# A change to a kernel

A Trainium2 kernel in raw Bass. Each change is traced through the code before it is run; then its result is given, and at the end why.

## The inputs

From the reference program:

~~~python
D_MODEL = 1024
BATCH = 1
SEQ = 512
DEPTH = 1
CHUNK = 64
POOL_WINDOWS = (2, 4, 8, 16)
POOL_GROUPS = len(POOL_WINDOWS)
D_POOL = D_MODEL // 2
POOL_GC = D_POOL // POOL_GROUPS
RWKV_HEAD = 64
D_RWKV = D_MODEL
RWKV_HEADS = D_RWKV // RWKV_HEAD
D_DECAY_LORA = 64
D_AAA_LORA = 64
D_GATE_LORA = 160
D_FF = 4 * D_MODEL
N_BRANCH = 2
D_SHIFTED = 3 * D_RWKV + D_DECAY_LORA + D_AAA_LORA + D_GATE_LORA
D_IN = D_POOL + D_SHIFTED + N_BRANCH * D_MODEL
SHIFT_SPLITS = (D_RWKV, 2 * D_RWKV, 3 * D_RWKV, 3 * D_RWKV + D_DECAY_LORA,
                3 * D_RWKV + D_DECAY_LORA + D_AAA_LORA)
ALPHA = (2 * DEPTH) ** 0.25
BETA = (8 * DEPTH) ** -0.25
LN_EPS = 1e-5
GN_EPS = 64e-5
kernel_name = "hybrid_pool_rwkv7_adaln_deepnorm"
_drawn_inputs = setup_inputs
def setup_inputs(seed: int = 0) -> dict:
    key = jax.random.key(seed)
    ks = jax.random.split(key, 28)
    L = DEPTH
    def nrm(k, shape, scale):
        return jax.random.normal(k, shape, jnp.float32) * scale
    return {
        "x": nrm(ks[0], (BATCH, SEQ, D_MODEL), 1.0),
        "c": nrm(ks[1], (BATCH, D_MODEL), 1.0),
        "w_ada": nrm(ks[2], (L, D_MODEL, 6 * D_MODEL), 0.5 * D_MODEL ** -0.5),
        "b_ada": nrm(ks[3], (L, 6 * D_MODEL), 0.02),
        "w_in": nrm(ks[4], (L, D_MODEL, D_IN), D_MODEL ** -0.5),
        "mu_shift": jax.random.uniform(ks[5], (L, D_SHIFTED), jnp.float32),
        "pool_mix": nrm(ks[6], (L, POOL_GROUPS, POOL_GC, POOL_GC), POOL_GC ** -0.5),
        "pool_scale": 1.0 + nrm(ks[7], (L, D_POOL), 0.1),
        "w_pool_up": nrm(ks[8], (L, D_POOL, D_MODEL), D_POOL ** -0.5),
        "w0": jax.random.uniform(ks[9], (L, D_RWKV), jnp.float32, -4.0, 1.0),
        "w_decay_up": nrm(ks[10], (L, D_DECAY_LORA, D_RWKV), 0.5 * D_DECAY_LORA ** -0.5),
        "a0": nrm(ks[11], (L, D_RWKV), 0.5),
        "w_aaa_up": nrm(ks[12], (L, D_AAA_LORA, D_RWKV), 0.5 * D_AAA_LORA ** -0.5),
        "w_gate_up": nrm(ks[13], (L, D_GATE_LORA, D_RWKV), D_GATE_LORA ** -0.5),
        "k_k": 0.85 + nrm(ks[14], (L, D_RWKV), 0.05),
        "k_a": 1.0 + nrm(ks[15], (L, D_RWKV), 0.05),
        "r_k": nrm(ks[16], (L, RWKV_HEADS, RWKV_HEAD), 0.1),
        "gn_g": 1.0 + nrm(ks[17], (L, D_RWKV), 0.05),
        "gn_b": nrm(ks[18], (L, D_RWKV), 0.02),
        "w_rwkv_up": nrm(ks[19], (L, D_RWKV, D_MODEL), D_RWKV ** -0.5),
        "w_out": nrm(ks[20], (L, D_MODEL, D_MODEL), BETA * D_MODEL ** -0.5),
        "ln1_g": 1.0 + nrm(ks[21], (L, D_MODEL), 0.05),
        "ln1_b": nrm(ks[22], (L, D_MODEL), 0.02),
        "w_ff1": nrm(ks[23], (L, D_MODEL, D_FF), D_MODEL ** -0.5),
        "w_ff2": nrm(ks[24], (L, D_FF, D_MODEL), BETA * D_FF ** -0.5),
        "ln2_g": 1.0 + nrm(ks[25], (L, D_MODEL), 0.05),
        "ln2_b": nrm(ks[26], (L, D_MODEL), 0.02),
    }
def setup_inputs(seed=0):
    import zlib
    import numpy as np
    out = dict(_drawn_inputs(seed))
    spreads = {}
    factors = {'w_decay_up': 5.059,
     'k_k': 8.0,
     'k_a': 5.424,
     'gn_g': 7.825,
     'gn_b': 28.394,
     'ln1_b': 2.713,
     'ln2_b': 2.806,
     'pool_scale': 3.348}
    for name, (base, spread) in spreads.items():
        noise = np.random.default_rng([zlib.crc32(name.encode()), seed]).standard_normal(out[name].shape)
        drawn = base * np.exp(spread * noise) if base else spread * noise
        out[name] = __import__('jax').numpy.asarray(drawn.astype(out[name].dtype))
    for name, factor in factors.items():
        out[name] = (out[name] * factor).astype(out[name].dtype)
    return out
~~~

## The kernel

This version passes the check below. Parts that the changes do not touch are left out, as marked.

~~~python
import itertools
from contextlib import ExitStack
import concourse.bass as bass
from concourse import mybir
P = 128
ALU = mybir.AluOpType
ACT = mybir.ActivationFunctionType
AX_X = mybir.AxisListType.X
F32 = mybir.dt.float32
F32R = mybir.dt.float32r
def build(nc, x, c, w_ada, b_ada, w_in, mu_shift, pool_mix, pool_scale, w_pool_up, w0, w_decay_up, a0,
          w_aaa_up, w_gate_up, k_k, k_a, r_k, gn_g, gn_b, w_rwkv_up, w_out, ln1_g, ln1_b, w_ff1, w_ff2,
          ln2_g, ln2_b, out):
    S, D = x.shape[1], x.shape[2]
    KT = D // P
    TB = S // P
    H = r_k.shape[1]
    N = r_k.shape[2]
    PAIRS = H * N // P
    C = 64
    NCH = S // C
    DP = pool_scale.shape[1]
    DW, DG = w_decay_up.shape[1], w_gate_up.shape[1]
    DG1 = DG - P
    COL_R = DP
    COL_K, COL_V = COL_R + D, COL_R + 2 * D
    COL_WA = COL_R + 3 * D
    COL_G0 = COL_WA + 2 * DW
    COL_G1 = COL_G0 + P
    EXPM = float(2.718281828459045 ** -0.5)
    ALPHA = 2.0 ** 0.25
    GN_EPS, LN_EPS = 64e-5, 1e-5
    SHIFT_TAIL = COL_G1 + DG1 - DP - 26 * P
    rows1 = dict(b_ada=0, mu=48, w0=74, a0=82, k_k=90, k_a=98, r_k=106, gn_g=114)
    rows2 = dict(gn_b=0, pool_scale=8, ln1_g=12, ln1_b=20, ln2_g=28, ln2_b=36, mu_tail=44)
    ctx = ExitStack()
    with ctx:
        def sb(name, shape, dt=F32):
            return ctx.enter_context(nc.sbuf_tensor(name, shape, dt))
        def same_place(*made):
            with ExitStack() as over:
                return [over.enter_context(nc.sbuf_tensor(*one)) for one in made]
        sems = {}
        def sem(name):
            if name not in sems:
                sems[name] = ctx.enter_context(nc.semaphore(name))
            return sems[name]
        xrows, res = same_place(("xrows", [P, TB, D], F32), ("res", [P, KT, S], F32))
        xt2, = same_place(("xt2", [P, TB, D], F32))
        h_hi, h_lo = sb("h_hi", [P, KT, S], F32R), sb("h_lo", [P, KT, S], F32R)
        y_lo, = same_place(("y_lo", [P, KT, S], F32R))
        h2_hi, = same_place(("h2_hi", [P, KT, S], F32R))
        y = sb("y", [P, KT, S])
        RING = 2
        w_raw = [sb(f"w_raw{s}", [P, KT, P]) for s in range(RING)]
        w_hi = [sb(f"w_hi{s}", [P, KT, P], F32R) for s in range(RING)]
        w_lo = [sb(f"w_lo{s}", [P, KT, P], F32R) for s in range(RING)]
        ln_rows, = same_place(("ln_rows", [P, 2, D], F32))
        G = sb("G", [P, KT, S])
        xr, t4, rk, xk = (G[:, 2 * m:2 * m + 2, :] for m in range(4))
        w_t1, = same_place(("w_t1", [P, KT, P], F32))
        aa, t1 = sb("aa", [P, S]), sb("t1", [P, S])
        left, = same_place(("left", [P, 2, S], F32))
        sg, t5 = sb("sg", [P, S]), sb("t5", [P, S])
        t2, t3 = sb("t2", [P, S]), sb("t3", [P, S])
# ... lines 66 to 72 stand in the diff
        ident = sb("ident", [P, P])
        ones_all = sb("ones_all", [P, P])
        ones_col = sb("ones_col", [P, 1])
        ones_head = sb("ones_head", [P, P])
        ones_pair = sb("ones_pair", [P, 2])
        mLT = sb("mLT", [P, C])
        mKR, zero_one = sb("mKR", [P, 2, C]), sb("zero_one", [P, 2, C])
        norms, inverse = sb("norms", [P, 2 * TB]), sb("inverse", [P, 2 * TB])
        params = sb("params", [P, 2 * P])
        derived = sb("derived", [P, 96])
        mod = sb("mod", [P, 48])
        OMM, OMKA, HW0, HA0, CCOL, CS, HKA = 0, 27, 35, 43, 51, 59, 67
        rec = sb("rec", [P, 16])
        gn = sb("gn", [P, 4, 16])
        DC = [sb(f"DC{s}", [P, 2, 2, NCH // 2]) for s in range(2)]
        wk = ExitStack()
        def quad_tile(name):
            return wk.enter_context(nc.sbuf_tensor(name, [P, 2, NCH, C], F32))
        b1, b2, b3, b4, b5, b6, b7, c1, c2, c3, c4, c5, c6, c7, c8, At, Bt, Kt, Rt = range(19)
        NT = 19
        BPT = 2 * NCH
        IB = NT * BPT
        Q = wk.enter_context(nc.sbuf_tensor("Q", [P, IB + 1, C], F32))
        identS = Q[:, IB, :]
        O = quad_tile("O")
        xvb = [quad_tile(f"xvb{s}") for s in range(2)]
        aa_odd = wk.enter_context(nc.sbuf_tensor("aa_odd", [P, S], F32))
        wk.close()
        st = ExitStack()
        NADA = 10
        def stb(name, shape, dt=F32):
            return st.enter_context(nc.sbuf_tensor(name, shape, dt))
        xtok = stb("xtok", [P, TB, D])
        ptab = stb("ptab", [P, 2, P])
        ada = [stb(f"ada{s}", [P, D]) for s in range(NADA)]
        acc = stb("acc", [P, 2, D])
        hf = [stb(f"hf{s}", [P, S]) for s in range(4)]
        crow = stb("crow", [KT, P])
        st.close()
        GP = DP // P
        h2_lo, = same_place(("h2_lo", [P, KT, S], F32R))
        y_hi = sb("y_hi", [P, KT, S], F32R)
        right_odd, = same_place(("right_odd", [P, S], F32))
        gate1 = sb("gate1", [P, D])
        w_hi.append(sb("w_hi2", [P, KT, P], F32R))
        w_lo.append(sb("w_lo2", [P, KT, P], F32R))
        w_raw.append(sb("w_raw4", [P, KT, P]))
        lnv, = same_place(("lnv", [P, S], F32))
        w_raw.append(sb("w_raw5", [P, KT, P]))
        *more, hi3, lo3 = same_place(("w_raw6", [P, KT, P], F32), ("w_raw7", [P, KT, P], F32), ("w_hi3", [P, KT, P], F32R), ("w_lo3", [P, KT, P], F32R))
        w_raw += [*more, w_t1]
        w_hi.append(hi3)
        w_lo.append(lo3)
        mp_hi, mp_lo = sb("mp_hi", [P, GP, S], F32R), sb("mp_lo", [P, GP, S], F32R)
        wmix, = same_place(("wmix", [P, GP, P], F32))
        a_hi, a_lo, a_sum = same_place(("a_hi", [P, 7, 2, S // 2], F32R), ("a_lo", [P, 7, 2, S // 2], F32R), ("a_sum", [P, 4, S // 2], F32))
        mix_hi, mix_lo = sb("mix_hi", [P, KT, S], F32R), sb("mix_lo", [P, KT, S], F32R)
        small = sb("small", [P, 64])
        stat = sb("stat", [P, 2 * TB, 6])
        b_low = [ctx.enter_context(nc.psum_tensor(f"bank{b}", [P, 512], F32)) for b in range(2)]
        pset = [ctx.enter_context(nc.psum_tensor(f"set{s}", [P, 2, 512], F32)) for s in range(3)]
        bank = [b_low[0][:, :], b_low[1][:, :]] + [pset[b // 2][:, b % 2, :] for b in range(6)]
        def in_bank(k):
            return bank[6 + k] if k < 2 else bank[k % 2]
        def halves(ap):
            return ap.rearrange("p (a t) -> p a t", a=2)
        def right(n):
            return (t2, right_odd)[n % 2][:, :]
        def h2_f32(f):
            return (t2[:, :], t3[:, :], left[:, 0, :], left[:, 1, :])[f % 4]
        def flat(t):
            return t[:, :, :, :].rearrange("p g c t -> p g (c t)")
        def of_q(t, q):
            return t[:, q, :, :].rearrange("p c t -> p (c t)")
        def blocks16(t):
            return t[:, :, :, :].rearrange("p g c t -> p (g c) t")
        HC = NCH // 2
        def block_of(t, g, c):
# ... lines 151 to 155 left out
        def by_half(t, rows=slice(0, P)):
            return Q[rows, t * BPT:(t + 1) * BPT, :].rearrange("p (h g c) v -> p g h (c v)", h=2, g=2)
        def one_g(t, g, rows=slice(0, P)):
            return by_half(t, rows)[:, g, :, :]
# ... lines 160 to 165 left out
        def psum_flat(s):
            return pset[s][:, :, :].rearrange("p g (h x) -> p g h x", h=2)
        def psum16(s):
            return pset[s][:, :, :].rearrange("p g (c v) -> p (g c) v", v=C)
        def psum_pair(s):
            return pset[s][:, :, :].rearrange("p g (c n v) -> p n (g c) v", n=2, v=C)
# ... lines 172 to 177 left out
        PE_ORDER = ["TB", "TK", "O", "BR0", "BR1", "lora0", "mod", "AT0", "AT1", "TV", "AD0", "AD1", "A2T", "norm0", "A4", "A4T",
                    "D1", "KR0", "KR1", "A8T", "D2", "W0", "inv0", "bonus", "D", "lora1", "K", "HD0", "HD1", "yT", "norm1", "gate",
# ... lines 180 to 184 left out
        def runs(name, it):
            if name in ("O", "mod", "yT", "gate"):
# ... lines 187 to 192 left out
        def set_of(name):
            return PE_ORDER.index(name) % 3
# ... lines 195 to 201 left out
        def wait_set_free(eng, name, it):
            at = made_at[name, it] - 2
            while at >= 0 and set_of(pe_items[at][0]) != set_of(name):
# ... lines 205 to 212 left out
            elif prev == "gate":
# ... lines 214 to 230 left out
        chunk_cols = [(COL_WA, P), (COL_G0, P), (COL_G1, DG1)]
# ... lines 232 to 236 left out
        COL_GP = COL_G1 + DG1
# ... lines 238 to 288 left out
        before, seen = [], {}
# ... lines 290 to 313 left out
        def first_chunk(it):
            return 5 + 6 * (it + 1)
        def landing(it, s):
            at = {1: -1, 3: 0, 9: 1} if it == QUADS else {1: -1, 7: 0, 9: 1, 16: 2, 18: 3, 21: 4}
            if it < 0:
                at = {0: -2, **at}
            return first_chunk(it) + at[s] if s in at else None
        def splitting(it, s):
            at = {1: 1, 3: 2, 9: 3} if it == QUADS else {1: 1, 7: 2, 9: 3, 14: 4, 18: 5, 21: 6}
            if it < 0:
                at = {0: 0, **at}
            return first_chunk(it) + at[s] if s in at else None
        def projected(k):
            n, m = (k - 3) // 6, (k - 3) % 6
            q = (0, 0, 1, 1, 0, 1)[m]
            if m in (0, 2):
                return xk[:, q, :], 8 + 2 * n + q, n, q
            if m in (1, 3):
                return xr[:, q, :], 2 * n + q, n, q
            return of_q(xvb[n % 2], q), 16 + 2 * n + q, n, q
        POOL_STEPS = {}
        for g, at in enumerate(((2, 3), (4, 5, 7), (8, 9, 10, 11), (12, 13, 14, 15, 16))):
            for step, s in enumerate(at):
                POOL_STEPS[QUADS - 1, s] = (g, step)
        block = ctx.enter_context(nc.Block())
        def col(idx, rows=P):
            return params[0:rows, idx:idx + 1]
        def der(idx, rows=P):
            return derived[0:rows, idx:idx + 1]
        def cut_to(k, tile):
            src = srcs[k]
            return tile[:, :, :] if src is None else tile[:, 0:src.shape[1], 0:src.shape[2]]
        def raw_part(k):
            return cut_to(k, w_raw[raw_of[k]])
        def part_of(k, buf):
            return cut_to(k, buf[slot_of(k)])
        def two_by(tile):
            return tile[:, :, :].rearrange("p k n -> p (k n)").rearrange("p (i f) -> p i f", i=2)
        def load_chunk(sp, k):
            if raw_before[k] is not None:
                sp.wait_ge(sem("lo_ready"), raw_before[k] + 1)
            if raw_of[k] == 7:
                sp.wait_ge(sem("w_used"), K_PU[KT - 1] + 1)
            sp.dma_start(raw_part(k), srcs[k]).then_inc(sem(f"w_in{raw_of[k]}"), 16)
        LAST_FORM = dict(B11="T2", B12="T3", B21="T4", B22="B22")
        def load_out(sp, o):
            z, at = o // 4, o % 4
            if o >= 3:
                sp.wait_ge(sem("lo_ready"), K_OUT + o - 3 + 1)
            src = w_out[0, 2 * P * at:2 * P * (at + 1), z * S:(z + 1) * S].rearrange("(i p) f -> p i f", p=P)
            sp.dma_start(two_by(w_raw[3 + o % 3]), src).then_inc(sem(f"w_in{3 + o % 3}"), 16)
        def load_quarter(sp, u, name):
            raw, i, z = QUARTERS[name]
            if u:
                wait_low(sp, 4 + FORMS.index(LAST_FORM[name]), u - 1)
                if name == "B11":
                    sp.wait_ge(sem("summed"), NSUM * u)
            elif name == "B22":
                sp.wait_ge(sem("w_used"), K_PU[KT - 1] + 1)
            else:
                sp.wait_ge(sem("lo_ready"), K_OUT + {"B11": 6, "B12": 7, "B21": 5}[name] + 1)
            src = w_ff2[0, (4 * u + 2 * i) * P:(4 * u + 2 * i + 2) * P, z * S:(z + 1) * S].rearrange("(i p) f -> p i f", p=P)
            sp.dma_start(two_by(w_raw[raw]), src).then_inc(sem(f"w_in{raw}"), 16)
        PRODUCTS = ((0, 4), (2, 0), (5, 4), (4, 6), (1, 4), (6, 6), (3, 4))
        OPENS = (True, True, False, True, False, False, False)
        FREED_BY = (6, None, 0, 5, 2, 3, 4)
        READ_INTO = ((0, 0), (0, 0), (0, 1), (2, 1), (2, 1), (0, 1), (2, 0))
        FIRST_READ = (0, 2, 3, 6)
        OUT_BANKS = ((4, 5, 0, 1), (2, 3, 6, 7))
        SUMS = ("T1", "T3", "T2", "T4")
        NSUM = len(SUMS)
        A_READY = ((1, 3), (2, 4), (5, 7), (5, 7), (6, 8), (6, 8), (6, 8))
        def lup_next(sp, n):
            for q in range(2):
                if n >= 1:
                    wait_made(sp, f"lora{q}", n - 2)
                cols = slice((2 * n + q) * P, (2 * n + q + 1) * P)
                sp.dma_start(lup[0:DW, q, 0, :], w_decay_up[0, :, cols]).then_inc(sem("lup_in"), 16)
                sp.dma_start(lup[DW:P, q, 0, :], w_aaa_up[0, :, cols]).then_inc(sem("lup_in"), 16)
        def gup_next(sp, n):
            if n >= 1:
                wait_made(sp, "gate", n)
# ... lines 396 to 402 stand in the diff
        def wait_low(eng, m, unit, units=0):
            if m in LO_BY_DVE and (unit or m > 3):
                eng.wait_ge(sem("lo_by_dve"), units * 5 + (5 * unit + m - 3))
            elif unit == 0 and m < 4:
                eng.wait_ge(sem("lo_ready"), K_FF + m + 1)
            elif m < 4:
                eng.wait_ge(sem("lo_ready"), units * 6 + (K_FF + 4 + 6 * (unit - 1) + 4 + m + 1))
            else:
                eng.wait_ge(sem("lo_ready"), units * 6 + (K_FF + 4 + 6 * unit + m - 7 + 1))
        def loop_link(eng, counts, q, per, step):
            base, seen = {name: counts.get(name, 0) for name in per}, {}
            def link(ins, name=None):
                name = name or step
                seen[name] = seen.get(name, 0) + 1
                ins.then_inc(sem(name), 1)
                eng.wait_ge(sem(name), q * per[name] + (base[name] + seen[name]))
            return link
        def rounds_done(counts, per, rounds):
            for name, n in per.items():
                counts[name] = counts.get(name, 0) + n * rounds
        @block.sync
        def _(sp):
            def prow(ap):
                return ap.rearrange("o (r f) -> (o r) f", f=P)
            rows = [(0, rows1["b_ada"], prow(b_ada)), (0, rows1["mu"], prow(mu_shift[:, 0:26 * P])), (0, rows1["w0"], prow(w0)),
                    (0, rows1["a0"], prow(a0)), (0, rows1["k_k"], prow(k_k)), (0, rows1["k_a"], prow(k_a)),
                    (0, rows1["r_k"], r_k.rearrange("o (r h) n -> (o r) (h n)", h=2)), (0, rows1["gn_g"], prow(gn_g)),
                    (1, rows2["gn_b"], prow(gn_b)), (1, rows2["pool_scale"], prow(pool_scale)), (1, rows2["ln1_g"], prow(ln1_g)),
                    (1, rows2["ln1_b"], prow(ln1_b)), (1, rows2["ln2_g"], prow(ln2_g)), (1, rows2["ln2_b"], prow(ln2_b)),
                    (1, rows2["mu_tail"], mu_shift[:, 26 * P:26 * P + DG1])]
            for q in range(2 * KT):
                sec, kt = (1, 0)[q // KT], q % KT
                if q >= NADA:
                    sp.wait_ge(sem("ada_used"), q - NADA + 1)
                if q == 2:
                    sp.wait_ge(sem("ptab_zero"), 1)
                if 2 <= q < 2 + len(rows):
                    tab, at, src = rows[q - 2]
                    sp.dma_start(ptab[at:at + src.shape[0], tab, 0:src.shape[1]], src).then_inc(sem("params_in"), 16)
                sp.dma_start(ada[q % NADA][:, :], w_ada[0, kt * P:(kt + 1) * P, sec * D:(sec + 1) * D]).then_inc(sem(f"ada_in{q % NADA}"), 16)
                if q == KT - 1:
                    for j in range(TB):
                        sp.dma_start(xtok[:, j, :], x[0, j * P:(j + 1) * P, :]).then_inc(sem("x_in"), 16)
            for tab, at, src in rows[2 * KT - 2:]:
                sp.dma_start(ptab[at:at + src.shape[0], tab, 0:src.shape[1]], src).then_inc(sem("params_in"), 16)
            for k in range(RING):
# ... lines 449 to 454 stand in the diff
                    lup_next(sp, n)
                if k == first_chunk(n - 1) and 1 <= n - 2 < QUADS:
                    gup_next(sp, n - 2)
                load_chunk(sp, k)
            for k in (K_UP, K_UP + 1):
                load_chunk(sp, k)
            sp.wait_ge(sem("y_ready"), QUADS)
            for g in range(GP):
                sp.dma_start(wmix[:, g, :], pool_mix[0, g]).then_inc(sem("wmix_in"), 16)
            load_chunk(sp, K_UP + 2)
            for o in range(2):
                load_out(sp, o)
            for k in range(K_UP + 3, K_PU[0] + 3):
                load_chunk(sp, k)
            sp.wait_ge(sem("mp_ready"), GP)
            load_out(sp, 2)
            for k in range(K_PU[0] + 3, K_PU[KT - 1] + 1):
                load_chunk(sp, k)
            for o in range(3, 6):
                load_out(sp, o)
            for m in (2, 0):
                load_chunk(sp, K_FF + m)
            load_out(sp, 6)
            load_chunk(sp, K_FF + 1)
            load_out(sp, 7)
            load_chunk(sp, K_FF + 3)
            load_quarter(sp, 0, "B22")
            sp.wait_ge(sem("pu_taken"), KT)
            for at, src in enumerate((ln2_g, ln2_b)):
                sp.dma_start(ln_rows[:, at, :], src.to_broadcast([P, D])).then_inc(sem("rows_in"), 16)
            for name in ("B21", "B11", "B12"):
                load_quarter(sp, 0, name)
            for u in range(1, NU):
                for m in range(4):
                    wait_low(sp, m, u - 1)
                    sp.dma_start(w_raw[CHUNK_RAW[m]][:, :, :], w_cols(w_ff1, (4 * u + m) * P)).then_inc(sem(f"w_in{CHUNK_RAW[m]}"), 16)
                for name in ("B11", "B12", "B22", "B21"):
                    load_quarter(sp, u, name)
            for j in (0, 2, 3, 1):
                sp.wait_ge(sem(f"out_ready{j}"), 1)
                sp.dma_start(out[0, j * P:(j + 1) * P, :], xt2[:, j, :]).then_inc(sem("stored"), 16)
            sp.wait_ge(sem("stored"), 16 * TB)
        @block.gpsimd
        def _(pool):
            counts = {}
            def link(ins, name=None):
                key = name or "pool_step"
                counts[key] = counts.get(key, 0) + 1
                ins.then_inc(sem(key), 1)
                pool.wait_ge(sem(key), counts[key])
            link(pool.memset(ptab[:, :, :], 0.0), "ptab_zero")
            link(pool.memset(ident[:, :], 0.0))
            link(pool.affine_select(out=ident[:, :], in_=ident[:, :], compare_op=ALU.not_equal, fill=1.0, base=0,
                                    pattern=[[-1, P]], channel_multiplier=1), "ident_ready")
            def keep_where(m, base, pattern, sign):
                v = m if len(pattern) == 1 else m.rearrange("p (b t) -> p b t", t=pattern[1][1])
                link(pool.affine_select(out=v, in_=v, compare_op=ALU.is_ge, fill=0.0, base=base, pattern=pattern,
                                        channel_multiplier=sign))
            def diagonal_blocks(m, size, width):
                keep_where(m, 0, [[-size, width // size], [0, size]], 1)
                keep_where(m, size - 1, [[size, width // size], [0, size]], -1)
            link(pool.memset(ones_col[:, :], 1.0), "ones_ready")
            for m in (mBR[:, :, :], mAT[:, :, :], mKR[:, :, :], mLT[:, :], ones_head[:, :]):
                link(pool.memset(m, 1.0))
            link(pool.memset(identS, 0.0))
            link(pool.memset(zero_one[:, :, :], 0.0))
            link(pool.memset(ones_pair[:, :], 0.0))
            link(pool.memset(ones_all[:, :], 1.0 / D))
            for t in range(16):
                link(pool.memset(rec[:, t:t + 1], 1.0 / (t + 1)))
            for z in range(2):
                half = slice(z * C, (z + 1) * C)
                link(pool.memset(ones_pair[half, z:z + 1], 1.0))
                diagonal_blocks(mBR[half, 0, :], 16, C)
                keep_where(mBR[half, 0, :], -1, [[1, C]], -1)
                keep_where(mBR[half, 1, :], 0, [[1, C]], -1)
                diagonal_blocks(mAT[half, 0, :], 16, C)
                keep_where(mAT[half, 0, :], -1, [[-1, C]], 1)
                keep_where(mLT[half, :], -1, [[16, C // 16], [0, 16]], -1)
# ... lines 534 to 608 left out
        def _(act):
# ... lines 610 to 630 left out
            def shift_first(k, dst, mucol, rows=P):
                act.wait_ge(sem("w_used"), k + 1)
                link(act.activation(dst, in_bank(k)[0:rows, :], ACT.Copy, scale=der(OMM + mucol, rows)), "kept")
# ... lines 634 to 641 left out
            for k, (dst, mucol, rows) in enumerate(((xwa, 24, P), (xg0, 25, P), (xg1, 26, DG1))):
                shift_first(k, dst[0:rows, :], mucol, rows)
# ... lines 644 to 647 left out
                else:
                    link(act.activation(dst[0:rows, :], dst[0:rows, :], ACT.Tanh, scale=0.5), "lora_act")
            def keep(tile, name, it):
                wait_made(act, name, it)
                link(act.activation(by_half(tile), psum_flat(set_of(name)), ACT.Copy), "act_kept")
                assert counts["act_kept"] == len(BY_ACT) * it + BY_ACT.index(name) + 1
            def keep_pair(x, z, name, it):
                wait_made(act, name, it)
                link(act.activation(two_halves(x, z, int(name[2])), psum_pair(set_of(name)), ACT.Copy), "act_kept")
                assert counts["act_kept"] == len(BY_ACT) * it + BY_ACT.index(name) + 1
            def keep_first(tile, h, it):
                wait_made(act, f"BR{h}", it)
                wait_kept(act, f"BR{h}", it)
                link(act.activation(one_half(tile, h), psum_pair(set_of(f"BR{h}"))[:, 0], ACT.Copy), "act_kept")
# ... lines 662 to 670 left out
            def lora_tanh(it, q):
# ... lines 672 to 677 left out
                ps = pset[set_of(f"lora{q}")]
                link(act.activation(sg[:, :], ps[:, 0, :], ACT.Tanh, bias=der(HW0 + m), scale=0.5), "lora_taken")
                link(act.activation((aa, aa_odd)[q][:, :], ps[:, 1, :], ACT.Tanh, bias=der(HA0 + m), scale=0.5), "lora_taken")
            def norm_root(it, q):
# ... lines 682 to 685 left out
                link(act.activation(norms[:, :], pset[set_of(f"norm{q}")][:, 0, 0:2 * TB], ACT.Sqrt), "norm_taken")
# ... lines 687 to 726 left out
            def slot(it, s):
# ... lines 728 to 760 left out
                if s == 4:
                    if work:
                        wait_kept(act, "AT1", it)
                        flip(lambda p, q: one_g(c2, q, slice(N * p, N * p + N)), lambda p, q: one_g(c1, p, slice(C * q, C * q + C)), "a_flipped")
# ... lines 765 to 793 left out
                if s == 10 and it == QUADS:
                    act.wait_ge(sem("gate_spread"), 1)
                    link(act.activation(gate1[:, :], pset[set_of("gate")][:, :, :].rearrange("p g t -> p (g t)"), ACT.Copy, scale=0.5), "gate_row")
# ... lines 797 to 804 left out
                if tail and s == 13:
# ... lines 806 to 808 left out
                    for q in range(2):
                        m = 2 * (it - 1) + q
                        link(act.activation(y[:, m, :], pset[set_of("yT")][:, q, :], ACT.Identity, scale=col(rows1["gn_g"] + m),
# ... lines 812 to 814 left out
                if work:
# ... lines 816 to 821 left out
                    if s == 20:
# ... lines 823 to 825 left out
                        flip(lambda p, q: O[C * q:C * q + C, p, :, :].rearrange("p (h c) v -> p h (c v)", h=2),
                             lambda p, q: one_g(b7, q, slice(N * p, N * p + N)), "oi_flipped")
# ... lines 828 to 968 left out
        def _(dve):
# ... lines 970 to 1010 left out
            def shift_rest(k, dst, mu_ap, rows=P):
                dve.wait_ge(sem("kept"), k + 1)
                link(dve.scalar_tensor_tensor(out=dst[:, 1:S], in0=in_bank(k)[0:rows, 0:S - 1], scalar=mu_ap,
                                              in1=dst[:, 1:S], op0=ALU.mult, op1=ALU.add), "shifted")
                assert counts["shifted"] == k + 1
            for k, (dst, mu_ap, rows) in enumerate(((xwa, col(48 + 24), P), (xg0, col(48 + 25), P), (xg1, col(P + 44, DG1), DG1))):
                shift_rest(k, dst[0:rows, :], mu_ap, rows)
                if k:
                    dve.wait_ge(sem("lora_act"), k + 1)
                    link(dve.tensor_scalar(dst[0:rows, :], dst[0:rows, :], 0.5, 0.5, ALU.mult, ALU.add), "lora_ready")
# ... lines 1021 to 1023 left out
            def keep_masked(x, z, masks, name, it):
                wait_made(dve, name, it)
                keep(dve.tensor_tensor(two_halves(x, z, int(name[2])), psum_pair(set_of(name)), over_half(masks), ALU.mult), name, it)
            def keep_pair(x, z, name, it):
                wait_made(dve, name, it)
                keep(dve.tensor_copy(two_halves(x, z, int(name[2])), psum_pair(set_of(name))), name, it)
            def keep_copy(tile, name, it):
                wait_made(dve, name, it)
                keep(dve.tensor_copy(by_half(tile), psum_flat(set_of(name))), name, it)
            def keep_zero_one(x, z, name, it):
                wait_made(dve, name, it)
                keep(dve.tensor_tensor(two_halves(x, z, int(name[2])), psum_pair(set_of(name)), over_half(zero_one), ALU.add), name, it)
            def keep_plus_one(tile, product, name, it):
# ... lines 1037 to 1039 left out
                keep(dve.tensor_tensor(blocks(tile), psum16(set_of(product)), over16(identS), ALU.add), name, it)
            def keep_sums(x, z, x_more, z_more, name, it):
                wait_made(dve, name, it)
                h = int(name[2])
                keep(dve.tensor_tensor(two_halves(x, z, h), psum_pair(set_of(name)), two_halves(x_more, z_more, h), ALU.add), name, it)
# ... lines 1045 to 1076 left out
            def unit_keys(n, q):
                m = 2 * n + q
                wait_made(dve, f"inv{q}", n - 1)
                link(dve.scalar_tensor_tensor(out=t1[:, :], in0=xk[:, q, :], scalar=col(90 + m), in1=pset[set_of(f"inv{q}")][:, 0, :],
# ... lines 1081 to 1104 left out
            def project(it, s):
# ... lines 1106 to 1108 left out
                if s in at and first_chunk(it) + at[s] < NCHUNK:
                    k = first_chunk(it) + at[s]
                    dst, mucol, _, _ = projected(k)
                    shift_rest(k, dst, col(48 + mucol))
            def slot(it, s):
                n = it + 1
                work, prep, tail = 0 <= it < QUADS, n < QUADS, it >= 1
                if s == 0 and tail:
                    wait_made(dve, "O", it)
                    dve.wait_ge(sem("oi_flipped"), 64 * it)
                    ps = pset[set_of("O")]
# ... lines 1120 to 1138 left out
                if s == 2 and tail:
                    cols = slice(8 + 8 * it, 16 + 8 * it)
                    wait_made(dve, "mod", it)
                    link(dve.tensor_tensor(mod[:, cols], pset[set_of("mod")][:, 0, 0:KT], params[:, cols], ALU.add), "mod2")
# ... lines 1143 to 1178 left out
                if s == 9:
# ... lines 1180 to 1182 left out
                    if work:
                        wait_made(dve, "bonus", it)
                        link(dve.tensor_tensor(flat(xvb[it % 2]), pset[set_of("bonus")][:, :, :], flat(xvb[it % 2]), ALU.mult), "bonus_taken")
# ... lines 1186 to 1203 left out
                if s == 14:
                    if prep:
                        norm_inverse(n, 1)
                    if tail:
                        pair = slice(2 * (it - 1), 2 * it)
                        dve.wait_ge(sem("y_turned"), 2 * it)
                        link(dve.tensor_tensor(y[:, pair, :], y[:, pair, :], flat(xvb[(it - 1) % 2]), ALU.add))
                        wait_made(dve, "gate", it)
                        link(dve.tensor_tensor(y[:, pair, :], y[:, pair, :], pset[set_of("gate")][:, :, :], ALU.mult), "y_ready")
# ... lines 1213 to 1233 left out
                if work and 21 <= s <= 26:
# ... lines 1235 to 1238 left out
                    ps = pset[set_of(f"S{at}")][:, 0, 0:2 * C].rearrange("p (q v) -> p q v", v=C)
# ... lines 1240 to 1337 left out
            def take(link, unit, at, row, units=0, sequence=PLAIN):
                wait_half(unit, sequence.index(at), row, units)
                half, z = READ_INTO[at][0] // 2, READ_INTO[at][1]
                tokens = slice(half * S // 2, (half + 1) * S // 2)
# ... lines 1342 to 1367 left out
            for n in range(KT):
                gate = G[:, 2 * (n % 4):2 * (n % 4) + 2, :]
                dve.wait_ge(sem("gated"), 2 * n + 2)
                dve.wait_ge(sem("w_used"), K_RU[n] + 1)
                link(dve.scalar_tensor_tensor(out=f2[:, :], in0=gate[:, 1, :], scalar=1.0, in1=bank[2 + n % 2], op0=ALU.add, op1=ALU.mult), "ru_taken")
                dve.wait_ge(sem("w_used"), K_PU[n] + 1)
                link(dve.scalar_tensor_tensor(out=f1[:, :], in0=gate[:, 0, :], scalar=1.0, in1=bank[6 + n % 2], op0=ALU.add, op1=ALU.mult), "pu_taken")
# ... lines 1375 to 1458 left out
            def gain(j):
# ... lines 1460 to 1464 left out
                for half, z, first in BACK[2:]:
                    columns_of = slice(z * S, (z + 1) * S)
# ... lines 1467 to 1497 left out
        def _(pe):
# ... lines 1499 to 1565 left out
            def at_block(t, rows, g, c):
                if t is O or t is xvb[0] or t is xvb[1]:
                    return t[rows, g, c, :]
                if NT <= t < 2 * NT:
                    return Q[rows, (t - NT) * BPT + g * NCH + c, :]
                return Q[rows, IB if t == IB else block_of(t, g, c), :]
            def by_head(t, p, q, c):
                return at_block(t, slice(N * p, N * p + N), q, c)
            def by_pair(t, p, q, c):
                return at_block(t, slice(C * q, C * q + C), p, c)
            def two_blocks(x, z, rows, g, c):
                first, second = block_of(x, g, c), IB if z == IB else block_of(z, g, c)
                return Q[rows, first:second + 1:second - first, :]
            def to_pairs(name, it, terms, back=0, chunks=range(NCH)):
                wait_set_free(pe, name, it)
                ps = pset[set_of(name)]
# ... lines 1582 to 1588 left out
            def to_heads(name, it, terms):
                wait_set_free(pe, name, it)
                ps = pset[set_of(name)]
# ... lines 1592 to 1595 left out
                                mm = pe.matmul(ps[N * p:N * p + N, q, c * C:(c + 1) * C], by_pair(left, p, q, c), by_pair(right, p, q, c),
                                               start=(m == 0), stop=(m == len(terms) - 1), skip_group_check=True)
                signal(mm, name, it)
            def both_to_pairs(name, it, left, x, z):
                wait_set_free(pe, name, it)
                ps, h = pset[set_of(name)], int(name[2])
                for c in range(HC):
                    for p in range(2):
                        for q in range(2):
                            rows = slice(N * p, N * p + N)
                            mm = pe.matmul(ps[C * q:C * q + C, p, 2 * c * C:2 * (c + 1) * C], by_head(left, p, q, HC * h + c),
                                           two_blocks(x, z, rows, q, HC * h + c), start=True, stop=True, skip_group_check=True)
                signal(mm, name, it)
            def both_to_heads(name, it, left, x, z):
                wait_set_free(pe, name, it)
                ps, h = pset[set_of(name)], int(name[2])
                for c in range(HC):
                    for p in range(2):
                        for q in range(2):
                            rows = slice(C * q, C * q + C)
                            mm = pe.matmul(ps[N * p:N * p + N, q, 2 * c * C:2 * (c + 1) * C], by_pair(left, p, q, HC * h + c),
                                           two_blocks(x, z, rows, p, HC * h + c), start=True, stop=True, skip_group_check=True)
                signal(mm, name, it)
            def state_step(it, c):
                name = f"S{c}"
                wait_set_free(pe, name, it)
                ps = pset[set_of(name)]
                for q in range(2):
                    for p in range(2):
                        mm = pe.matmul(ps[N * p:N * p + N, 0, q * C:(q + 1) * C], by_head(b4, p, q, c), by_head(b5, p, q, c - 1),
                                       start=True, stop=True, skip_group_check=True)
                signal(mm, name, it)
            def lora(it, q):
                name = f"lora{q}"
                pe.wait_ge(sem("lup_in"), 64 * (it + 2))
                pe.wait_ge(sem("lora_act"), 1)
                if it < 0:
                    pe.wait_ge(sem("shifted"), 3)
                wait_set_free(pe, name, it)
                ps = pset[set_of(name)]
                pe.matmul(ps[:, 0, :], lup[0:DW, q, 0, :], xwa[0:DW, :], start=True, stop=True)
                signal(pe.matmul(ps[:, 1, :], lup[DW:P, q, 0, :], xwa[DW:P, :], start=True, stop=True), name, it)
            def norm(it, q):
                name = f"norm{q}"
                pe.wait_ge(sem("squared"), 2 * (it + 1) + q + 1)
                wait_set_free(pe, name, it)
                for j in range(TB):
                    mm = pe.matmul(pset[set_of(name)][:, 0, 2 * j:2 * j + 2], (t1[:, :], rk[:, 1, :])[q][:, j * P:(j + 1) * P], ones_pair[:, :],
                                   start=True, stop=True, skip_group_check=True)
                signal(mm, name, it)
            def inverse_norm(it, q):
                name = f"inv{q}"
                pe.wait_ge(sem("inverse_ready"), 2 * (it + 1) + q + 1)
                wait_set_free(pe, name, it)
                for j in range(TB):
                    for z in range(2):
                        mm = pe.matmul(pset[set_of(name)][N * z:N * z + N, 0, j * P:(j + 1) * P],
                                       inverse[:, 2 * j + z:2 * j + z + 1].to_broadcast([P, N]), ident[:, :],
                                       start=True, stop=True, skip_group_check=True)
                signal(mm, name, it)
            def modulation(it):
                pe.wait_ge(sem("ada2_used"), KT * it)
                wait_set_free(pe, "mod", it)
                for f in range(KT):
                    mm = pe.matmul(pset[set_of("mod")][:, 0, f:f + 1], ada_sum(it - 1)[:, f * P:(f + 1) * P], ones_col[:, :],
                                   start=True, stop=True, skip_group_check=True)
                signal(mm, "mod", it)
            def bonus(it):
                pe.wait_ge(sem("rk_ready"), 2 * it + 2)
                wait_set_free(pe, "bonus", it)
                for q in range(2):
                    mm = pe.matmul(pset[set_of("bonus")][:, q, :], ones_head[:, :], rk[:, q, :], start=True, stop=True)
                signal(mm, "bonus", it)
            def spread_gate(z, first):
                for f in range(KT):
                    mm = pe.matmul(pset[z][:, f // 4, f % 4 * P:(f % 4 + 1) * P], mod[:, first + f:first + f + 1].to_broadcast([P, P]), ident[:, :],
                                   start=True, stop=True, skip_group_check=True)
                mm.then_inc(sem("gate_spread"), 1)
# ... lines 1674 to 1686 stand in the diff
                if s == 0:
                    if work:
                        pe.wait_ge(sem("bk_made"), 2 * it + 1)
                        to_pairs("TB", it, [(c7, IB)])
                        pe.wait_ge(sem("bk_made"), 2 * it + 2)
                        to_pairs("TK", it, [(c8, IB)])
                    if tail:
                        wait_kept(pe, "S6", it - 1)
                        to_pairs("O", it, [(b6, b5)], 1, range(1, NCH))
                if s == 1 and work:
                    pe.wait_ge(sem("prepared"), 2 * it + 2)
                    pe.wait_ge(sem("rt_made"), 2 * it + 2)
                    both_to_pairs("BR0", it, Bt, At, Rt)
                    both_to_pairs("BR1", it, Bt, At, Rt)
                if s == 2:
                    if prep:
                        lora(it, 0)
                    if tail:
                        modulation(it)
                if s == 3 and work:
                    both_to_pairs("AT0", it, At, Bt, IB)
                    both_to_pairs("AT1", it, At, Bt, IB)
                    pe.wait_ge(sem("shifted"), 9 + 6 * it)
                    to_pairs("TV", it, [(xvb[it % 2], IB)])
                if s == 4 and work:
                    wait_kept(pe, "BR0", it)
                    wait_kept(pe, "AT0", it)
                    both_to_heads("AD0", it, b2, b1, IB)
                    wait_kept(pe, "BR1", it)
                    wait_kept(pe, "AT1", it)
                    both_to_heads("AD1", it, b2, b1, IB)
                    to_heads("A2T", it, [(b1, b2)])
                if s == 5 and prep:
                    norm(it, 0)
                if s == 6 and work:
                    wait_kept(pe, "AD0", it)
                    wait_kept(pe, "AD1", it)
                    wait_kept(pe, "A2T", it)
                    to_pairs("A4", it, [(b5, b4)])
                    to_pairs("A4T", it, [(b4, b5)])
                    wait_kept(pe, "A2I", it)
                    to_pairs("D1", it, [(std(c1), b6)])
                if s == 7 and work:
                    both_to_pairs("KR0", it, Kt, At, Rt)
                    both_to_pairs("KR1", it, Kt, At, Rt)
                if s == 8:
                    if work:
                        wait_kept(pe, "A4", it)
                        wait_kept(pe, "A4T", it)
                        to_heads("A8T", it, [(b1, b2)])
                        wait_kept(pe, "D1", it)
                        wait_kept(pe, "A4I", it)
                        to_heads("D2", it, [(std(b4), b7)])
                        wait_kept(pe, "KR0", it)
                        wait_kept(pe, "KR1", it)
                        wait_kept(pe, "TV", it)
                        to_heads("W0", it, [(c6, c5)])
                    if prep:
                        inverse_norm(it, 0)
                if s == 9 and work:
                    bonus(it)
                if s == 10 and work:
                    wait_kept(pe, "A8T", it)
                    wait_kept(pe, "D2", it)
                    to_pairs("D", it, [(std(b5), b6)])
                if s == 11 and prep:
                    lora(it, 1)
                if s == 12 and work:
                    pe.wait_ge(sem("lt_masked"), it + 1)
                    wait_kept(pe, "D", it)
                    to_heads("K", it, [(b3, b6)])
                    both_to_heads("HD0", it, b6, b3, IB)
                    both_to_heads("HD1", it, b6, b3, IB)
                if s == 13:
                    if it == QUADS:
                        pe.wait_ge(sem("mods_ready"), 3)
                        wait_set_free(pe, "gate", it)
                        spread_gate(set_of("gate"), 16)
# ... lines 1765 to 1856 left out
            def quarters(unit, free, units=0, last=False):
                sequence = LAST if last else PLAIN
                for place, at in enumerate(sequence):
# ... lines 1860 to 1862 left out
                    for row in range(2):
# ... lines 1864 to 1867 left out
                        for b in range(2):
                            to = bank[first + row][:, b * S // 2:(b + 1) * S // 2]
                            columns = slice((2 * row + b) * P, (2 * row + b + 1) * P)
# ... lines 1871 to 1980 left out
_INS = ['x', 'c', 'w_ada', 'b_ada', 'w_in', 'mu_shift', 'pool_mix', 'pool_scale', 'w_pool_up', 'w0', 'w_decay_up', 'a0',
        'w_aaa_up', 'w_gate_up', 'k_k', 'k_a', 'r_k', 'gn_g', 'gn_b', 'w_rwkv_up', 'w_out', 'ln1_g', 'ln1_b', 'w_ff1',
# ... lines 1983 to 2002 left out
~~~

## The check

Each version is built for the chip and then run in the instruction-level simulator with its race detector on. The run must end, and the outputs must be finite and agree with the reference within bounds. A version can fail by a data race, a semaphore race, a deadlock, NaN or inf, wrong values, a read of memory that it has not written, or a refusal by the build. The simulator fills memory that was never written with NaN and refuses most reads of bytes that still belong to an earlier tile. The race detector takes semaphore waits and drains, with what follows from them, as order. Queue order serves between TensorE's matmuls and transposes, except in the row-tile case below; on another engine it does not order a compute instruction's write after an earlier compute instruction's read, whatever the distance. It also counts as data races, when nothing orders them, two engines on one PSUM bank and 32-partition quadrant, reads included; two matmuls from different row tiles of one tiling mode into one bank and quadrant; and two Pool instructions in which different Q7 cores both read or both write the same 16 partitions, the cores being counted from each operand's start partition. A wait on an engine's compute instruction covers its earlier compute instructions. Most reads of SBUF or PSUM bytes last written under another tensor's name are refused, padding included.

## Change 1, to the kernel above

~~~diff
--- before.py
+++ after.py
@@ -66,7 +66,7 @@
         f1, f2 = t2, t3
         UP = [aa, t1, sg, t5]
         w_raw += same_place(("w_raw2", [P, KT, P], F32), ("w_raw3", [P, KT, P], F32))
-        xg0, xg1 = sb("xg0", [P, S]), sb("xg1", [DG1, S])
+        xg0, xg1 = sb("xg0", [P, S]), sb("xg1", [2 * DG1, S])
         lup = sb("lup", [P, 2, 3, P])
         mBR, mAT = sb("mBR", [P, 2, C]), sb("mAT", [P, 2, C])
         xwa, scanm = sb("xwa", [P, S]), sb("scanm", [P, S])
@@ -396,7 +396,7 @@
             for q in range(2):
                 cols = slice((2 * n + q) * P, (2 * n + q + 1) * P)
                 sp.dma_start(lup[:, q, 1, :], w_gate_up[0, 0:P, cols]).then_inc(sem("gup_in"), 16)
-                sp.dma_start(lup[0:DG1, q, 2, :], w_gate_up[0, P:DG, cols]).then_inc(sem("gup_in"), 16)
+                sp.dma_start(lup[DG1 * q:DG1 * (q + 1), q, 2, :], w_gate_up[0, P:DG, cols]).then_inc(sem("gup_in"), 16)
         LO_BY_DVE = (2, 3, 4, 5, 6)
         BACK = ((0, 0, 2), (0, 1, 0), (1, 1, 2), (1, 0, 6))
         PLAIN, LAST = (0, 1, 2, 3, 4, 5, 6), (0, 1, 2, 3, 5, 4, 6)
@@ -449,6 +449,8 @@
                 load_chunk(sp, k)
             lup_next(sp, 0)
             gup_next(sp, 0)
+            sp.wait_ge(sem("lora_ready"), 2)
+            sp.dma_start(xg1[DG1:2 * DG1, :], xg1[0:DG1, :]).then_inc(sem("xg1_twice"), 16)
             for k in range(RING, K_UP):
                 n = (k - 5) // 6
                 if k == first_chunk(n - 1) and 1 <= n < QUADS:
@@ -1674,13 +1676,16 @@
             def out_gate(it):
                 pe.wait_ge(sem("gup_in"), 64 * it)
                 pe.wait_ge(sem("lora_ready"), 2)
+                pe.wait_ge(sem("xg1_twice"), 16)
                 if it == QUADS:
                     pe.wait_ge(sem("gate_row"), 1)
                 wait_set_free(pe, "gate", it)
+                o = pset[set_of("gate")]
                 for q in range(2):
-                    o = pset[set_of("gate")][:, q, :]
-                    pe.matmul(o, lup[:, q, 1, :], xg0[:, :], start=True, stop=False)
-                    mm = pe.matmul(o, lup[0:DG1, q, 2, :], xg1[:, :], start=False, stop=True)
+                    pe.matmul(o[:, q, :], lup[:, q, 1, :], xg0[:, :], start=True, stop=False)
+                for q in range(2):
+                    rows = slice(DG1 * q, DG1 * (q + 1))
+                    mm = pe.matmul(o[:, q, :], lup[rows, q, 2, :], xg1[rows, :], start=False, stop=True)
                 signal(mm, "gate", it)
             def slot(it, s):
                 work, prep, tail = 0 <= it < QUADS, it + 1 < QUADS, it >= 1
~~~

### Trace

1. The diff in order.
 - `xg1` grows from `[DG1, S]` to `[2 * DG1, S]`; the partition count changes, the bytes per partition stay at 4*S.
 - `gup_next`: the second DMA now targets `lup[DG1 * q:DG1 * (q + 1), q, 2, :]` instead of `lup[0:DG1, q, 2, :]`; semaphore `gup_in` is unchanged.
 - sync block: after `gup_next(sp, 0)`, a wait `lora_ready >= 2` and an SBUF to SBUF DMA from `xg1[0:DG1]` to `xg1[DG1:2*DG1]` on the new semaphore `xg1_twice`.
 - `out_gate`: a new wait on `xg1_twice` at 16; two full-K matmuls first, then two 32-row matmuls on rows `DG1*q`.

2. Sizes. `DG` is 160, so `DG1 = 160 - 128 = 32`, and `xg1` is [64, 512]. 64 partitions fit in 128. A [32, 512] fp32 tensor already takes 2048 bytes on every partition, so no space is added. For q = 0 the rows are 0:32, for q = 1 they are 32:64. Both start at legal 32-row positions, and `lup` and `xg1` start on the same partition in each matmul.

3. Does the widened `xg1` disturb its writers? The ScalarE loop calls `shift_first(k, dst[0:rows, :], mucol, rows)` with rows `DG1` for `xg1`, and the VectorE loop calls `shift_rest(k, dst[0:rows, :], mu_ap, rows)` likewise. Both still touch rows 0:32 only. Rows 32:64 have one writer in the printed lines, the new DMA, under the name `xg1`. This closes.

4. `lup` slot 2. For n = 0: q = 0 writes `lup[0:32, 0, 2, :]`, q = 1 writes `lup[32:64, 1, 2, :]`, 16 each on `gup_in`, with slot 1 adding 16 each, so 64 per round. `out_gate` waits `gup_in >= 64 * it`, with `it` = 1 first; the count is unchanged. The later read uses `lup[rows, q, 2, :]` with the same rows, so each read byte is written. The refill for n >= 1 still waits `wait_made(sp, "gate", n)`. The signal is on the last matmul, and the Trainium skill, on TensorE, states that matmuls complete in program order, so that signal also covers q = 0.

5. PSUM banks in `out_gate`. `o[:, 0, :]` and `o[:, 1, :]` are the two banks of one set. Row tile 0 writes the first, row tile 32 writes the second. Could two row tiles of one tiling mode meet in one bank? Each bank gets one 32-row matmul, so no. Accumulation: `start=True` on each bank comes before its `start=False`, and the second `start=True` is in another bank; the Trainium skill, on PSUM, gives the cleared zero region as one bank only, so bank 0's partial sum survives.

6. Who satisfies the new sync wait? The VectorE lines are
 `for k, (dst, mu_ap, rows) in enumerate(((xwa, ...), (xg0, ...), (xg1, ...)))`, with `if k:` and then `dve.wait_ge(sem("lora_act"), k + 1)` followed by an increment of `lora_ready`.
 k = 0 gives no increment, k = 1 raises `lora_ready` to 1, k = 2 raises it to 2. So the value 2 requires the pass k = 2, the `xg1` pass, to complete.

7. What does pass k = 2 need? `shift_rest(2, ...)` waits `kept >= 3`, which ScalarE gives from `shift_first(2, ...)`. That one waits `act.wait_ge(sem("w_used"), k + 1)`, so `w_used >= 3`: the projection by weight chunk 2 must be done. Chunk 2 is the `COL_G1` chunk: `chunk_cols = [(COL_WA, P), (COL_G0, P), (COL_G1, DG1)]` gives chunks 0, 1, 2, and `projected(k)` begins its numbering at `(k - 3) // 6`, which agrees. Chunk 2's weights arrive through `load_chunk(sp, 2)`, with `sp.dma_start(raw_part(k), srcs[k])`.

8. Is chunk 2 loaded before the new wait? On the sync queue the order is
 `for k in range(RING): load_chunk(sp, k)`, then `lup_next(sp, 0)`, `gup_next(sp, 0)`, then the new `sp.wait_ge(sem("lora_ready"), 2)`, then `for k in range(RING, K_UP)`. `RING = 2`, and no printed line reassigns it, although lists such as `w_raw` are appended to later. So the first loop issues chunks 0 and 1. The second loop's first trip is k = 2: n = (2 - 5) // 6 = -1, neither side condition applies (`1 <= n` fails, and `n - 2` is -3), and it would call `load_chunk(sp, 2)`. That call stands after the wait.

9. Could another engine load chunk 2? The loop from `RING` to `K_UP` issues it on `sp`, and every printed `load_chunk` call is on `sp`. Some lines of other blocks are left out, yet a second load of the same chunk would have no role beside the printed one. Could `lora_ready` get another increment? The only printed place is the pass with k = 1 and k = 2, and `out_gate`, which waits for 2 as well, treats 2 as the final value.

10. Run it. Chunks 0 and 1 land; TensorE makes banks for k = 0 and 1; ScalarE and VectorE finish `xwa` and `xg0`; `lora_ready` becomes 1. The split of chunk 2 then waits for its `w_in` semaphore, which stays at 0. `w_used` stops at 2, ScalarE waits for 3, VectorE waits for `kept` 3, and the sync engine waits for `lora_ready` 2. The cycle is sync → VectorE → ScalarE → TensorE → weight split → sync. The sync engine executes its stream in order, so the k = 2 load cannot pass the wait.

11. The remaining place, the copy DMA itself: source rows 0:32 and destination rows 32:64 are disjoint, 16 increments match the wait at 16, and its reads would follow the final `xg1` write. It is never issued.

12. Weighing. The layout, banks and counts of the gate matmuls hold. The one fault is the placement of the sync wait before the load that feeds it; it depends on no schedule and comes before any output. The forecast is a hang early in the run, with the sync, scalar, vector and tensor engines stopped around chunk 2.

Verdict before the run: it deadlocks (chance of passing: 2 in 100).

### Result

The version deadlocked.

~~~text
DeadlockException: Deadlock detected!
simulate(): machine quiescent with 7 timeline(s) still parked — deadlock:
  Core 0: DVE waits for ACT, ACT waits for SP, SP waits for DVE.
  The program has branches, so an instruction said to be still to come may never run.
  Core 0: DVE is stuck at I-2640 (TensorScalarPtr, kernel.py:1015): kept (Sem165) is 1 and must be >= 2. ACT I-1004 (Activation, kernel.py:635) would add 1, but comes 5 instructions after I-997, where ACT is stuck; 25 more instructions would add to it.
  Core 0: ACT is stuck at I-997 (EventSemaphore, just before kernel.py:631): w_in0 (Sem114) is 16 and must be >= 32. SP I-107 (DMACopy, kernel.py:357) would add 16, but comes 1 instruction after I-105, where SP is stuck; 34 more instructions would add to it.
  Core 0: SP is stuck at I-105 (DMACopy, kernel.py:453): lora_ready (Sem118) is 0 and must be >= 2. DVE I-2643 (TensorScalarPtr, kernel.py:1022) would add 1, but comes 2 instructions after I-2640, where DVE is stuck; 1 more instruction would add to it.
  Core 0: PE is stuck at I-4658 (EventSemaphore, just before kernel.py:1542): lo_ready (Sem120) is 2 and must be >= 3. PL I-580 (TensorTensor, kernel.py:546) would add 1, but PL is stuck at it; 82 more instructions would add to it.
  Core 0: PL is stuck at I-580 (TensorTensor, kernel.py:546): hi_ready (Sem145) is 2 and must be >= 3. ACT I-998 (Activation, kernel.py:631) would add 1, but comes 1 instruction after I-997, where ACT is stuck; 101 more instructions would add to it.
~~~

## Trying a fix

Steps 8 and 10 found this fault. SP is stuck at I-105, `lora_ready` 0 of 2; ACT needs `w_in0` at 32, which DMACopy I-107 behind that wait supplies; DVE needs `kept` 2. The copy must follow the early chunk loads and precede `gup_next(sp, 1)`; `first_chunk(0)` does both.

~~~diff
--- before.py
+++ after.py
@@ -450,10 +450,11 @@
             lup_next(sp, 0)
             gup_next(sp, 0)
-            sp.wait_ge(sem("lora_ready"), 2)
-            sp.dma_start(xg1[DG1:2 * DG1, :], xg1[0:DG1, :]).then_inc(sem("xg1_twice"), 16)
             for k in range(RING, K_UP):
                 n = (k - 5) // 6
                 if k == first_chunk(n - 1) and 1 <= n < QUADS:
                     lup_next(sp, n)
+                    if n == 1:
+                        sp.wait_ge(sem("lora_ready"), 2)
+                        sp.dma_start(xg1[DG1:2 * DG1, :], xg1[0:DG1, :]).then_inc(sem("xg1_twice"), 16)
                 if k == first_chunk(n - 1) and 1 <= n - 2 < QUADS:
                     gup_next(sp, n - 2)
~~~

At k = 11 chunks 0 to 10 are already issued, and `lup_next(sp, 1)` has waited for both lora products of round -1, so `lora_ready` can reach 2. The copy runs once, before `gup_next(sp, 1)` waits for gate 1, so 16 suffices. Remaining risks are the widened rows sharing bytes with `w_raw2`, whose load likely follows `y_ready`, and the untested row tiles. Both look ordered, so a pass is expected. Chance of passing: 90 in 100.

The patched version passed the check.

The run confirms that the moved wait ends the deadlock and that the layout and matmul order pass together; the patched version was not run on a chip. The patch cures the fault and keeps the whole change. It gives up an early copy: the copy now follows the waits in `lup_next(sp, 1)`, and chunk 11 onward follows it. That `w_raw2`'s load "likely follows `y_ready`" was a guess, since `raw_of` is left out.

## Why change 1 failed

A wait must not precede, on its own queue, work that its increment depends on; the rule follows from the code and the message. Before the change nothing blocked between the two load loops: `lup_next` and `gup_next` wait only when `n >= 1`. A chip would hang too; the Trainium skill on debugging hangs lists unsatisfiable semaphore waits as a cause.

The trace in hindsight. The forecast of a hang was right; steps 6 to 8 decided it.

Step 10 is false in detail. "ScalarE and VectorE finish `xwa` and `xg0`": `xg0` is not finished, since `kept` is 1. "`lora_ready` becomes 1": it is 0. "stays at 0": `w_in0` is at 16 and needs 32. "ScalarE waits for 3" of `w_used`: it waits on `w_in0`. "VectorE waits for `kept` 3": it waits for 2. The reported cycle has three engines; TensorE is outside it. The placement of chunk 2's split in ScalarE's stream is in left-out lines, which step 10 guessed at.

Step 9 rested partly on left-out lines; the message confirms that a sync DMA is the missing one. The patched version keeps the new `xg1` and `lup` layout and the matmul order, which bears out steps 3 to 5 for the simulator.

To carry over. When a wait is added to a queue, trace its increment back through every engine and check that nothing it needs, a load or any other instruction, stands later on that same queue.
